# A change to a kernel

A Trainium2 kernel in raw Bass. Each change is traced through the code before it is run; then its result is given, and at the end why.

## The inputs

From the reference program:

~~~python
D_MODEL = 1024
BATCH = 1
SEQ = 512
DEPTH = 1
D_RNN = 1280
N_RNN_BLOCKS = 10
RNN_BLOCK = D_RNN // N_RNN_BLOCKS
RNN_CONV_WIDTH = 4
LRU_C = 8.0
N_HEADS = 8
HEAD_DIM = 128
D_ATTN = N_HEADS * HEAD_DIM
Q_BLOCK = 128
D_FF = 3 * D_MODEL
FFN_CONV_WIDTH = 3
RMS_EPS = 1e-6
SPLIT_SIZES = (D_RNN, D_RNN, D_ATTN, D_ATTN, D_ATTN, N_HEADS, 2 * D_MODEL)
D_IN = sum(SPLIT_SIZES)
N_MOD = 6
kernel_name = "hybrid_rglru_fox_convffn_adaln"
_drawn_inputs = setup_inputs
def setup_inputs(seed: int = 0) -> dict:
    key = jax.random.key(seed)
    ks = iter(jax.random.split(key, 40))
    nrm = lambda shape, s: jax.random.normal(next(ks), shape, jnp.float32) * s
    L = DEPTH
    a0 = jax.random.uniform(next(ks), (L, D_RNN), jnp.float32, 0.9, 0.999)
    return {
        "x": nrm((BATCH, SEQ, D_MODEL), 1.0),
        "c": nrm((BATCH, D_MODEL), 1.0),
        "w_ada": nrm((L, D_MODEL, N_MOD * D_MODEL), D_MODEL ** -0.5),
        "b_ada": nrm((L, N_MOD * D_MODEL), 0.01),
        "g_norm1": 1.0 + nrm((L, D_MODEL), 0.02),
        "w_in": nrm((L, D_MODEL, D_IN), D_MODEL ** -0.5),
        "w_rnn_conv": nrm((L, RNN_CONV_WIDTH, D_RNN), RNN_CONV_WIDTH ** -0.5),
        "b_rnn_conv": nrm((L, D_RNN), 0.01),
        "w_lru_a": nrm((L, N_RNN_BLOCKS, RNN_BLOCK, RNN_BLOCK), RNN_BLOCK ** -0.5),
        "b_lru_a": nrm((L, D_RNN), 0.01),
        "w_lru_i": nrm((L, N_RNN_BLOCKS, RNN_BLOCK, RNN_BLOCK), RNN_BLOCK ** -0.5),
        "b_lru_i": nrm((L, D_RNN), 0.01),
        "lru_lambda": jnp.log(a0) - jnp.log1p(-a0),
        "b_fgate": 3.0 + nrm((L, N_HEADS), 0.1),
        "w_proj_rnn": nrm((L, D_RNN, D_MODEL), D_RNN ** -0.5),
        "w_proj_attn": nrm((L, D_ATTN, D_MODEL), D_ATTN ** -0.5),
        "w_out": nrm((L, D_MODEL, D_MODEL), D_MODEL ** -0.5),
        "g_norm2": 1.0 + nrm((L, D_MODEL), 0.02),
        "w_ffn_up": nrm((L, D_MODEL, 2 * D_FF), D_MODEL ** -0.5),
        "w_ffn_conv": nrm((L, FFN_CONV_WIDTH, D_FF), FFN_CONV_WIDTH ** -0.5),
        "b_ffn_conv": nrm((L, D_FF), 0.01),
        "w_ffn_down": nrm((L, D_FF, D_MODEL), D_FF ** -0.5),
        "w_ada_final": nrm((D_MODEL, 2 * D_MODEL), D_MODEL ** -0.5),
        "b_ada_final": nrm((2 * D_MODEL,), 0.01),
        "g_final": 1.0 + nrm((D_MODEL,), 0.02),
    }
def setup_inputs(seed=0):
    import zlib
    import numpy as np
    out = dict(_drawn_inputs(seed))
    spreads = {}
    factors = {'b_ada': 3.691,
     'g_norm1': 5.088,
     'b_rnn_conv': 8.0,
     'b_lru_a': 35.389,
     'b_lru_i': 31.582,
     'b_fgate': 64.0,
     'g_norm2': 4.952,
     'b_ffn_conv': 37.322,
     'b_ada_final': 5.46,
     'g_final': 9.714}
    for name, (base, spread) in spreads.items():
        noise = np.random.default_rng([zlib.crc32(name.encode()), seed]).standard_normal(out[name].shape)
        drawn = base * np.exp(spread * noise) if base else spread * noise
        out[name] = __import__('jax').numpy.asarray(drawn.astype(out[name].dtype))
    for name, factor in factors.items():
        out[name] = (out[name] * factor).astype(out[name].dtype)
    return out
~~~

## The kernel

This version passes the check below. Parts that the changes do not touch are left out, as marked.

~~~python
import concourse.bass as bass
from concourse import mybir
from contextlib import ExitStack
FP32 = mybir.dt.float32
F32R = mybir.dt.float32r
BF16 = mybir.dt.bfloat16
ACT = mybir.ActivationFunctionType
ALU = mybir.AluOpType
AX_X = mybir.AxisListType.X
ds = bass.ds
P = 128
T = 512
NB = T // P
D = 1024
KD = D // P
DR = 1280
NR = DR // P
H = 8
DFF = 3 * D
NF = DFF // P
EPS = 1e-6
# ... lines 22 to 25 left out
COL_XR, COL_GR = 0, DR
# ... lines 27 to 31 left out
C_RNN = 0
C_MIX = C_RNN + NR
C_ATT = C_MIX + 2 * KD
C_PRA = C_ATT + 4 * H // 2
C_OUT = C_PRA + KD // 2
# ... lines 37 to 55 stand in the diff
                 out):
    ctx = ExitStack()
    with ctx:
        def sem(name):
            return ctx.enter_context(nc.semaphore(name))
# ... lines 61 to 63 left out
        def at(name, kb, shape, dtype=FP32):
            return nc.alloc_sbuf_tensor_at(name, shape, dtype, offset=base + int(kb * KB))
        HI, LO = 0, 1
# ... lines 67 to 69 left out
        yrnn = at("yrnn", 80, [P, 2, NR, T], F32R)
        qk = at("qk", 80, [P, 2, 2, 2, T], F32R)
        sig_a = at("sig_a", 96, [P, KD, T])
# ... lines 73 to 79 stand in the diff
        rg = at("rg", 120, [P, 2, T])
# ... lines 81 to 85 left out
        xc = at("xc", 144, [P, 2, T])
# ... lines 87 to 96 stand in the diff
        prob = at("prob", 178, [P, 2, 1280])
# ... lines 98 to 103 left out
        cv = at("cv", 144, [P, 2, T])
# ... lines 105 to 111 stand in the diff
        fl1 = at("fl1", 194, [H, T])
# ... lines 113 to 125 stand in the diff
        bfg = at("bfg", 204.125, [H, 1])
# ... lines 127 to 133 stand in the diff
        ss2, rs2 = cols(40, NB), cols(44, NB)
        ms3, rs3 = cols(48, NB), cols(52, NB)
# ... lines 136 to 149 stand in the diff
        w_pr_v = w_proj_rnn[0].rearrange("(k p) n -> p k n", p=P)
# ... lines 151 to 154 left out
        w_la_v = w_lru_a[0].rearrange("n c d -> c n d")
        w_li_v = w_lru_i[0].rearrange("n c d -> c n d")
        x_v = x[0].rearrange("(b p) d -> p b d", p=P)
        out_v = out[0].rearrange("(b p) d -> p b d", p=P)
        vec_loaded = sem("vec_loaded")
# ... lines 160 to 173 stand in the diff
        w_used = sem("w_used")
        tile0 = sem("tile0")
# ... lines 176 to 181 stand in the diff
        lam_exp = sem("lam_exp")
        ms1_sum = sem("ms1_sum")
# ... lines 184 to 199 stand in the diff
        fl_mm = sem("fl_mm")
# ... lines 201 to 236 left out
        mb_mul = sem("mb_mul")
# ... lines 238 to 246 stand in the diff
        x1n_mm = sem("x1n_mm")
# ... lines 248 to 256 left out
        h2_lo = sem("h2_lo")
# ... lines 258 to 271 left out
        o_add = sem("o_add")
# ... lines 273 to 279 left out
        def wait_from(eng, s, value):
            if not isinstance(value, int) or value > 0:
                eng.wait_ge(s, value)
# ... lines 283 to 291 left out
        def _(sp):
            def load(c0, i, src, k, n, stride=2):
                s = c0 % 2
                sp.wait_ge(w_lo, c0 + 1 + stride * i)
                sp.dma_start(wraw[:, s, 0:k * n].rearrange("p (k n) -> p k n", k=k), src)\
# ... lines 297 to 318 stand in the diff
                load(C_MIX + 2, j, cols_of(w_pr_v, P * j, P), NR, P)
                load(C_MIX + 3, j, cols_of(w_in_v, COL_MR + 2 * P + P * j, P), KD, P)
                load_ada(4 + j, cols_of(w_ada_v, 4 * T + T * j, T))
            load(C_MIX + 14, 0, cols_of(w_pr_v, 6 * P, P), NR, P)
            load(C_MIX + 15, 0, cols_of(w_pr_v, 7 * P, P), NR, P)
            def load_nF(i4):
                row = nF_dram.rearrange("(a h) t -> a (h t)", a=1)[:, ds(i4 * (T // 2), 2 * T)]
# ... lines 326 to 342 left out
            for cc in range(4):
                load(C_PRA + cc, 0, cols_of(w_pa_v, 256 * cc, 256), KD, 256)
                if cc == 1:
                    sp.wait_ge(pv_mm, H)
                    sp.wait_ge(xT_stored, 16)
                    sp.dma_start(x1T[:, :, :], xT_dram).then_inc(xT_loaded, 16)
# ... lines 349 to 354 left out
            for idx in range(10, 12):
                load_up(idx - 9)
                load_ada(idx, cols_of(w_ada_v, T * idx, T))
            with sp.Fori(3, 7) as i:
                load_up(i)
# ... lines 360 to 371 stand in the diff
                load(C_DOWN + 1, i, rows_of[:, 2:4], 2, D)
            for b in range(NB):
                for half in range(2):
                    if b == NB - 1 and half == 1:
                        sp.wait_ge(o_last, 1)
                    else:
                        sp.wait_ge(o_add, 2 * b + half + 1)
                    cs = slice(T * half, T * half + T)
                    sp.dma_start(out_v[:, b, cs], o_nat[:, b, cs]).then_inc(out_stored, 16)
            sp.wait_ge(out_stored, 16 * 2 * NB)
        @block.gpsimd
        def _(pool):
# ... lines 384 to 391 left out
            pool.tensor_copy(identb[:, :], ident[:, :]).then_inc(consts, 1)
            pool.memset(ones[:, :], 1.0).then_inc(consts, 1)
            pool.memset(onesrow[:, :], 1.0).then_inc(consts, 1)
            with pool.Fori(0, NR // 2) as i:
                for t in range(2):
                    pool.wait_ge(sig_done, 4 * i + t + 1)
                    pool.wait_ge(conv_tap, 6 * i + 3 * t + 3)
                    pool.tensor_tensor(ig[:, t], ig[:, t], xc[:, t], ALU.mult).then_inc(ix_done, 1)
                for t in range(2):
                    pool.wait_ge(gelu_done, 2 * i + t + 1)
                    pool.wait_ge(scan_done, 2 * i + t + 1)
                    pool.tensor_tensor(gl[:, t], gl[:, t], th[:, t], ALU.mult).then_inc(y_done, 1)
# ... lines 404 to 410 stand in the diff
                s = c0 % 2
                ae.wait_ge(w_loaded[s], landed(c0, i, stride))
                ae.wait_ge(w_used, c0 + 1 + stride * i)
                ae.activation(wsplit[:, s, HI, 0:n], wraw[:, s, 0:n], ACT.Copy).then_inc(w_hi, 1)
            def rows(a, r0, src, n):
# ... lines 416 to 424 stand in the diff
            rows(1, V_BA - V_ROWS_A, as_rows(b_lru_a[0]), NR)
# ... lines 426 to 459 stand in the diff
                if t == 0:
                    ae.wait_ge(tile0, first(C_RNN, i))
                else:
                    ae.wait_ge(w_used, whole(C_RNN, i))
                ae.activation(xc[:, t], ps[:, t, :], ACT.Identity,
                              scale=vec[:, ds(V_CW + 3 * NR + t + 2 * i, 1)],
                              bias=vec[:, ds(V_CB + t + 2 * i, 1)]).then_inc(conv0, 1)
            def lru_high(i):
                ae.wait_ge(lru_loaded, 32 + 32 * i)
# ... lines 469 to 472 left out
            def gates_first(i):
# ... lines 474 to 481 left out
                for t in range(2):
                    ae.activation(ig[:, t], ps[:, 6 + t, :], ACT.Sigmoid,
                                  bias=vec[:, ds(V_BI + t + 2 * i, 1)]).then_inc(sig_done, 1)
                for t in range(2):
                    ae.activation(rg[:, t], ps[:, 4 + t, :], ACT.Sigmoid,
                                  bias=vec[:, ds(V_BA + t + 2 * i, 1)]).then_inc(sig_done, 1)
            def gates_exp(i, pair=(0, 1)):
                for t in pair:
                    ae.wait_ge(sig_done, 4 * i + 3 + t)
                    for dst, col, fn in ((av, sp_m8, ACT.Exp), (ev, sp_m16, ACT.Exp), (th, sp_p8, ACT.Tanh)):
                        ae.activation(dst[:, t], rg[:, t], fn, scale=col[:, ds(2 * i + t, 1)])\
                          .then_inc(exp_done, 1)
            def gates_sqrt(i):
                for t in range(2):
# ... lines 496 to 503 stand in the diff
                    gates_exp(i - 1)
                conv_first(i, 1)
                hi(C_RNN + 2, i)
# ... lines 507 to 623 left out
            for cc in range(4):
                hi(C_OUT + 1 + cc)
                for t in range(2):
# ... lines 627 to 629 left out
                    ae.activation(sq2[:, t], x1T[:, jt], ACT.Square).then_inc(sq_done, 1)
# ... lines 631 to 633 left out
            ae.activation(rs2, ss2, ACT.Sqrt).then_inc(ms2_sqrt, 1)
            hi(C_UP + 1)
            for k in range(KD):
                ae.wait_ge(h2_tmp, k + 1)
# ... lines 638 to 643 stand in the diff
                    n = 2 * (c0 - C_DOWN) + u
                    ae.wait_ge(act_done, n + 1 + 4 * i)
                    ae.activation(act_s[:, 2 * (c0 % 2) + u, HI], act[:, n + 4 * i], ACT.Copy)\
                      .then_inc(act_hi, 1)
            def up_step(i, following, weights=True):
                if weights:
                    hi(C_UP + 1, i)
                for t in range(2):
# ... lines 652 to 656 left out
                    ae.activation(cv[:, t], ps[:, t, :], ACT.Identity,
                                  scale=vec[:, ds(V_FW + 2 * NF + t + 2 * i, 1)],
                                  bias=vec[:, ds(V_FB + t + 2 * i, 1)]).then_inc(fconv0, 1)
# ... lines 660 to 672 left out
            for b in range(NB):
                for half in range(2):
                    n = 2 * b + half
                    ae.wait_ge(x2_add, n + 1)
                    ae.activation(sqe[:, b, half], x2[:, b, T * half:T * half + T], ACT.Square,
                                  accum_out=ss3[:, n:n + 1]).then_inc(ms3_sum, 1)
                ae.wait_ge(ms3_mean, 2 * b + 2)
                ae.activation(rs3[:, b:b + 1], ms3[:, b:b + 1], ACT.Sqrt).then_inc(ms3_sqrt, 1)
        @block.vector
        def _(ve):
            F = FP32
            def lo(c0, i=0, n=2048, stride=2):
                s = c0 % 2
                ve.wait_ge(w_hi, c0 + 1 + stride * i)
# ... lines 687 to 719 stand in the diff
                ins.then_inc(lam_step, 1)
                n += 1
                ve.wait_ge(lam_step, n)
            ve.wait_ge(lam_exp, 1)
# ... lines 724 to 731 left out
            lam_do(ve.tensor_tensor(lam_p, lam_p, lam_t, ALU.mult))
            lam_do(ve.tensor_scalar(lam_u, lam, -1.0, 0.0, ALU.mult, ALU.max))
            lam_do(ve.tensor_tensor(lam_p, lam_p, lam_u, ALU.add))
# ... lines 735 to 772 stand in the diff
            def conv(i, t):
                ve.wait_ge(conv0, 2 * i + t + 1)
                for d in range(1, 4):
                    if d > 1:
                        ve.wait_ge(conv_tap, 6 * i + 3 * t + d - 1)
                    ve.scalar_tensor_tensor(xc[:, t, d:T], ps[:, t, 0:T - d],
                                            vec[:, ds(V_CW + (3 - d) * NR + t + 2 * i, 1)], xc[:, t, d:T],
                                            ALU.mult, ALU.add).then_inc(conv_tap, 1)
            def xr_split(i, t):
                wait_from(ve, gate_mm, 4 * i)
                ve.wait_ge(conv_tap, 6 * i + 3 * t + 3)
                ve.tensor_copy(xrs[:, t, HI], xc[:, t]).then_inc(xr_part, 1)
# ... lines 785 to 797 left out
            def recur(i, t):
                ve.wait_ge(sqrt_done, 2 * i + t + 1)
                ve.wait_ge(ix_done, 2 * i + t + 1)
                ve.tensor_tensor(ig[:, t], ev[:, t], ig[:, t], ALU.mult).then_inc(u_done, 1)
# ... lines 802 to 804 left out
            def y_split(i, t):
                ve.wait_ge(y_done, 2 * i + t + 1)
                ve.tensor_copy(yrnn[:, HI, 2 * i + t], gl[:, t]).then_inc(y_part, 1)
                ve.wait_ge(y_part, 4 * i + 2 * t + 1)
# ... lines 809 to 815 stand in the diff
                    decay(i - 1, 0)
# ... lines 817 to 821 left out
                if inner:
                    recur(i - 1, 0)
                    recur(i - 1, 1)
                    y_split(i - 1, 0)
# ... lines 826 to 831 stand in the diff
                ve.wait_ge(sigr_done, j + 1)
                ve.wait_ge(w_used, whole(c0, i))
                ve.tensor_tensor(merged_a[:, j], ps[:, 2 if c0 != C_MIX + 15 else 3, :], merged_a[:, j], ALU.mult)\
# ... lines 835 to 1026 left out
            def up_step(i, following, idx=None, weights=True):
                if weights:
                    lo(C_UP + 1, i)
                for t in range(2):
# ... lines 1031 to 1033 left out
                    for d in range(1, 3):
                        if d > 1:
                            ve.wait_ge(fconv_tap, 4 * i + 2 * t + d - 1)
                        ve.scalar_tensor_tensor(cv[:, t, d:T], ps[:, t, 0:T - d],
                                                vec[:, ds(V_FW + (2 - d) * NF + t + 2 * i, 1)],
                                                cv[:, t, d:T], ALU.mult, ALU.add).then_inc(fconv_tap, 1)
                following(i)
                for t in range(2):
# ... lines 1042 to 1045 left out
                        ve.wait_ge(w_used, whole(C_UP + 1, i))
# ... lines 1047 to 1065 stand in the diff
                down_lo(C_DOWN + 2, i)
            down_lo(C_END - 1)
            def gate_y(b):
                for half in range(2):
                    n, cs = 2 * b + half, slice(T * half, T * half + T)
                    ve.wait_ge(down_mm, n + 1)
                    ve.tensor_tensor(x2[:, b, cs], ps[:, n, :], bc[:, 0, cs], ALU.mult).then_inc(x2_mul, 1)
                for half in range(2):
# ... lines 1074 to 1080 stand in the diff
                    gate_y(b + 1)
                ve.wait_ge(ms3_sum, 2 * b + 2)
                ve.tensor_tensor(ms3[:, b:b + 1], ss3[:, 2 * b:2 * b + 1], ss3[:, 2 * b + 1:2 * b + 2], ALU.add)\
# ... lines 1084 to 1088 left out
                ve.reciprocal(rs3[:, b:b + 1], rs3[:, b:b + 1]).then_inc(rs3_done, 1)
# ... lines 1090 to 1099 stand in the diff
            def mm3(dst, lhs, rhs, start, stop):
                te.matmul(dst, lhs(LO), rhs(HI), start=start, stop=False)
                te.matmul(dst, lhs(HI), rhs(LO), start=False, stop=False)
# ... lines 1103 to 1107 left out
            def project(c0, x_, bank, t, n=256, kk=KD, ready=None):
                for k in range(kk):
                    if ready:
                        ready(k)
                    ins = mm3(ps[:, bank, :], w_tile(c0 % 2, k, t, n), features(x_, k), k == 0, k == kk - 1)
                return ins
            def project2(c0, x_, bank, ready):
                for k in range(KD):
                    ready(k)
                    for t in range(2):
                        ins = mm3(ps[:, bank + t, :], w_tile(c0 % 2, k, t, 256), features(x_, k),
# ... lines 1119 to 1140 stand in the diff
                if k >= 4:
                    te.wait_ge(xT_copied, k - 3)
                for b in range(NB):
# ... lines 1144 to 1165 stand in the diff
                for t in range(2):
# ... lines 1167 to 1170 left out
            def rnn_step(i, peeled=False):
                te.wait_ge(w_lo, whole(C_RNN, i))
                if peeled:
                    project2(C_RNN, h, 0, lambda k: te.wait_ge(h_lo, k + 1))
                else:
                    te.wait_ge(conv_tap, 6 * i)
                    project(C_RNN, h, 0, 0).then_inc(tile0, 1)
# ... lines 1178 to 1189 left out
            def proj_rnn(c0, bank, i=0, y_ready=None):
                te.wait_ge(w_lo, whole(c0, i))
                project(c0, yrnn, bank, 0, P, NR, y_ready).then_inc(w_used, 1)
            te.wait_ge(conv_tap, 3 * NR)
            gate_mr(C_MIX, 0)
            gate_mr(C_MIX + 1, 1)
            te.wait_ge(gelu_done, NR)
            te.wait_ge(fw_lo, 1)
            for k in range(KD):
                ins = mm3(ps[0:H, 3, :], lambda part: fws[:, part, k], features(h, k), k == 0, k == KD - 1)
            ins.then_inc(fl_mm, 1)
# ... lines 1201 to 1213 stand in the diff
            te.wait_ge(fl_step, 6)
            for b in range(NB):
                ins = te.transpose(ps[:, 1, H * b:H * b + H], nF[:, P * b:P * b + P], ident[0:H, 0:H])
            ins.then_inc(nFq_mm, 1)
# ... lines 1218 to 1222 left out
            def v_proj(i):
                te.wait_ge(w_lo, whole(C_ATT + 2, i, 4))
                s = C_ATT % 2
                for b in range(NB):
                    if b % 2 == 0:
                        te.wait_ge(att_lo, 3 + b // 2 + 6 * i)
                    for k in range(KD):
                        ins = mm3(ps[:, b // 2, 256 * (b % 2):256 * (b % 2) + 256],
# ... lines 1231 to 1334 left out
            def x1_transposes(half, blocks=range(NB)):
                for b in blocks:
                    for j in range(4):
                        ins = te.transpose(ps[:, 4 + b, P * j:P * j + P], x1T[:, 4 * half + j, P * b:P * b + P],
# ... lines 1339 to 1358 left out
            for b in range(NB):
                ins = te.matmul(ps[:, 2, b:b + 1], sqacc[:, P * b:P * b + P], ones[:, 0:1], start=True, stop=True)
# ... lines 1361 to 1365 left out
            def up_step(i, peeled=False):
                te.wait_ge(w_lo, whole(C_UP, i))
                if peeled:
                    project2(C_UP, h, 0, lambda k: te.wait_ge(h2_lo, k + 1))
# ... lines 1370 to 1377 left out
            up_step(0, peeled=True)
# ... lines 1379 to 1387 stand in the diff
                return mm3(ps[:, 2 * b + half, :], lambda part: act_s[:, 2 * s + u, part, P * b:P * b + P],
                           lambda part: wsplit[:, s, part, D * u + T * half:D * u + T * half + T], start, stop)
            def down_chunk(c0, i=0, start=False):
                te.wait_ge(w_lo, whole(c0, i))
                te.wait_ge(act_lo, 2 * (c0 - C_DOWN) + 2 + 4 * i)
# ... lines 1393 to 1399 stand in the diff
                            ins = down_half(c0 % 2, u, b, half, start and u == 0, False)
                ins.then_inc(w_used, 1)
# ... lines 1402 to 1435 left out
~~~

## The check

Each version is built for the chip and then run in the instruction-level simulator with its race detector on. The run must end, and the outputs must be finite and agree with the reference within bounds. A version can fail by a data race, a semaphore race, a deadlock, NaN or inf, wrong values, a read of memory that it has not written, or a refusal by the build. The simulator fills memory that was never written with NaN and refuses most reads of bytes that still belong to an earlier tile.

## Change 1, to the kernel above

~~~diff
--- before.py
+++ after.py
@@ -37,19 +37,19 @@
 C_UP = C_OUT + KD // 2
 C_DOWN = C_UP + NF
 C_END = C_DOWN + NF // 2
-V_C, V_BADA = 0, KD
-V_G1 = V_BADA + 8 * KD
+V_BADA = 0
+V_G1 = V_BADA + 5 * KD
 V_CW = V_G1 + KD
 V_ROWS_A = V_CW + 4 * NR
 V_CB = V_ROWS_A
 V_BA, V_BI, V_LAM = V_CB + NR, V_CB + 2 * NR, V_CB + 3 * NR
 V_G2 = V_LAM + NR
-V_GF = V_G2 + KD
-V_ROWS_B = V_GF + KD
+V_ROWS_B = V_G2 + KD
 V_FW = V_ROWS_B
 V_FB = V_FW + 3 * NF
 V_END = V_FB + NF
-M_SH1, M_SC1, M_GT1, M_SH2, M_SC2, M_GT2, M_SHF, M_SCF = (KD * v for v in range(8))
+M_SH1, M_SC1, M_GT1, M_SH2, M_SC2 = (KD * v for v in range(5))
+N_COLS, N_START = 10, 4
 def hybrid_block(nc, x, c, w_ada, b_ada, g_norm1, w_in, w_rnn_conv, b_rnn_conv, w_lru_a, b_lru_a,
                  w_lru_i, b_lru_i, lru_lambda, b_fgate, w_proj_rnn, w_proj_attn, w_out, g_norm2,
                  w_ffn_up, w_ffn_conv, b_ffn_conv, w_ffn_down, w_ada_final, b_ada_final, g_final,
@@ -73,7 +73,6 @@
         x1T = at("x1T", 80, [P, KD, T])
         act = at("act", 80, [P, NF, T])
         x_nat = at("x_nat", 112, [P, NB, D])
-        xs_nat = at("xs_nat", 128, [P, NB, D])
         xT_out = at("xT_out", 80, [P, KD, T])
         yatt = at("yatt", 112, [P, 2, H, T], F32R)
         x1_nat = at("x1_nat", 128, [P, NB, D])
@@ -87,10 +86,14 @@
         xrs = at("xrs", 148, [P, 2, 2, T], F32R)
         lru_raw = at("lru_raw", 156, [P, 2, 2, P])
         lru_w = at("lru_w", 180, [P, 2, 2, 2, P], F32R)
-        sq1 = at("sq1", 144, [P, D])
+        sq1 = at("sq1", 96, [P, NB, D])
+        ada_first = at("ada_first", 128, [P, 6, 4, T])
         ada_raw = at("ada_raw", 160, [P, 2, 4, T])
         ada_acc = at("ada_acc", 176, [P, T])
+        ada_diag = at("ada_diag", 178, [P, T])
         htmp = at("htmp", 180, [P, 2, T])
+        diag1 = at("diag1", 184, [P, T])
+        cact_rows = at("cact_rows", 188, [P, KD, P])
         merged_a = at("merged_a", 144, [P, KD, T])
         pt = at("pt", 160, [P, 2, 1280], F32R)
         vh = at("vh", 170, [P, 2, NB, 2 * P], F32R)
@@ -105,7 +108,8 @@
         gg = at("gg", 148, [P, 2, T])
         act_s = at("act_s", 160, [P, 4, 2, T], F32R)
         sqe = at("sqe", 144, [P, NB, 2, T])
-        bc = at("bc", 176, [P, 3, D])
+        bc = at("bc", 178, [P, 3, D])
+        g_rows = at("g_rows", 190, [P, D])
         o_nat = at("o_nat", 80, [P, NB, D])
         x2 = at("x2", 96, [P, NB, D])
         nF = at("nF", 192, [H, T])
@@ -113,13 +117,12 @@
         fl2 = at("fl2", 196, [H, T])
         onesrow = at("onesrow", 198, [H, T])
         vrows = at("vrows", 192, [P, 3, P])
-        fin_rows = at("fin_rows", 194, [3 * KD, P])
         ident = at("ident", 200, [P, P])
         ones = at("ones", 200.5, [P, P])
         identb = at("identb", 201, [P, P], BF16)
         maskb = at("maskb", 201.25, [P, P], BF16)
         vec = at("vec", 201.5, [P, V_END])
-        mod = at("mod", 203, [P, 8 * KD])
+        mod = at("mod", 203, [P, 5 * KD])
         fw = at("fw", 203.25, [P, KD, H])
         fws = at("fws", 203.5, [P, 2, KD, H], F32R)
         nFq = at("nFq", 204, [P, NB, H])
@@ -127,7 +130,7 @@
         small = at("small", 204.25, [P, 160])
         def cols(a, n):
             return small[:, a:a + n]
-        cact, csig = cols(0, KD), cols(8, KD)
+        cact, csig, ccol = cols(0, KD), cols(8, KD), cols(152, KD)
         gs1 = cols(16, KD)
         gs2 = cols(24, KD)
         ss1, rs1 = cols(32, NB), cols(36, NB)
@@ -136,14 +139,12 @@
         lam_a, lam_e, lam_t, lam_u, lam_p = (cols(56 + NR * j, NR) for j in range(5))
         sp_m8, sp_m16, sp_p8 = (cols(106 + NR * j, NR) for j in range(3))
         ss3 = cols(136, 2 * NB)
-        fin_cols = at("fin_cols", 205, [P, 3 * KD])
         nmx = at("nmx", 205.125, [P, 2, NB])
         psum_row = at("psum_row", 205.25, [P, 2, NB])
         rsum = at("rsum", 205.375, [P, 2, NB])
         ps = ctx.enter_context(nc.psum_tensor("ps", [P, 8, T], FP32))
         xT_dram = nc.dram_tensor("xT_dram", [P, KD, T], FP32).ap()
         nF_dram = nc.dram_tensor("nF_dram", [H, T], FP32).ap()
-        fin_dram = nc.dram_tensor("fin_dram", [3 * KD, P], FP32).ap()
         w_in_v = w_in[0].rearrange("(k p) n -> p k n", p=P)
         w_ada_v = w_ada[0].rearrange("(k p) n -> p k n", p=P)
         w_adf_v = w_ada_final.rearrange("(k p) n -> p k n", p=P)
@@ -160,14 +161,15 @@
         small_loaded = sem("small_loaded")
         x_loaded = [sem(f"x_loaded{b}") for b in range(NB)]
         w_loaded = [sem(f"w_loaded{s}") for s in range(RING)]
+        c_loaded = sem("c_loaded")
+        ada_first_loaded = [sem(f"ada_first_loaded{n}") for n in range(2 * N_START)]
         ada_loaded = [sem(f"ada_loaded{s}") for s in range(2)]
         lru_loaded = sem("lru_loaded")
         xT_stored = sem("xT_stored")
         xT_loaded = sem("xT_loaded")
         nF_stored = sem("nF_stored")
         nF_loaded = sem("nF_loaded")
-        fin_stored = sem("fin_stored")
-        fin_loaded = sem("fin_loaded")
+        bc_loaded = sem("bc_loaded")
         out_stored = sem("out_stored")
         w_hi = sem("w_hi")
         w_lo = sem("w_lo")
@@ -176,6 +178,7 @@
         consts = sem("consts")
         vec_mm = sem("vec_mm")
         vec_ok = sem("vec_ok")
+        cact_row = sem("cact_row")
         csig_done = sem("csig_done")
         cact_done = sem("cact_done")
         lam_step = sem("lam_step")
@@ -184,16 +187,18 @@
         ms1_mean = sem("ms1_mean")
         ms1_sqrt = sem("ms1_sqrt")
         rs1_done = sem("rs1_done")
-        xs_done = sem("xs_done")
+        diag1_done = sem("diag1_done")
+        rs1_mm = sem("rs1_mm")
         xT_mm = sem("xT_mm")
         xT_copied = sem("xT_copied")
-        xsT_mm = sem("xsT_mm")
         gs_done = sem("gs_done")
         h_tmp = sem("h_tmp")
         h_hi = sem("h_hi")
         h_lo = sem("h_lo")
         ada_part = sem("ada_part")
         ada_mm = sem("ada_mm")
+        ada_pick = sem("ada_pick")
+        ada_sum = sem("ada_sum")
         ada_out = sem("ada_out")
         fw_hi = sem("fw_hi")
         fw_lo = sem("fw_lo")
@@ -238,9 +243,7 @@
         mb_add = sem("mb_add")
         mb_hi = sem("mb_hi")
         mb_lo = sem("mb_lo")
-        fin_done = sem("fin_done")
-        fin_mm = sem("fin_mm")
-        fin_row = sem("fin_row")
+        bc_done = sem("bc_done")
         x1_done = sem("x1_done")
         sq_done = sem("sq_done")
         sq_added = sem("sq_added")
@@ -297,22 +300,37 @@
                   .then_inc(w_loaded[s], 16)
             def load_ada(idx, src):
                 for s in range(2):
-                    wait_from(sp, ada_part, 8 * idx + 4 * s - 4)
+                    sp.wait_ge(ada_part, 8 * idx + 4 * s - 20)
                     sp.dma_start(ada_raw[:, s], src[:, 4 * s:4 * s + 4, :]).then_inc(ada_loaded[s], 16)
             def cols_of(v, col, n):
                 return v[:, :, ds(col, n)]
-            for idx in range(2):
-                load_ada(idx, cols_of(w_ada_v, T * idx, T))
+            def load_first(n):
+                if n >= 6:
+                    sp.wait_ge(ada_mm, 1)
+                sp.dma_start(ada_first[:, n % 6],
+                             cols_of(w_ada_v, T * (n // 2), T)[:, 4 * (n % 2):4 * (n % 2) + 4, :])\
+                  .then_inc(ada_first_loaded[n], 16)
+            sp.dma_start(ccol, c[0].rearrange("(k p) -> p k", p=P)).then_inc(c_loaded, 16)
+            load_first(0)
+            load_first(1)
             for b in range(NB):
                 sp.dma_start(x_nat[:, b], x_v[:, b]).then_inc(x_loaded[b], 16)
-            for idx in range(2, 4):
-                load_ada(idx, cols_of(w_ada_v, T * idx, T))
-            with sp.Fori(0, NR // 2) as i:
+            for n in range(2, 6):
+                load_first(n)
+            load(C_RNN, 0, cols_of(w_in_v, COL_XR, 256), KD, 256)
+            load_first(6)
+            load_first(7)
+            load(C_RNN + 1, 0, cols_of(w_in_v, COL_GR, 256), KD, 256)
+            def load_lru(blocks):
+                sp.dma_start(lru_raw[:, 0], w_la_v[:, blocks, :]).then_inc(lru_loaded, 16)
+                sp.dma_start(lru_raw[:, 1], w_li_v[:, blocks, :]).then_inc(lru_loaded, 16)
+            sp.wait_ge(ada_part, 8)
+            load_lru(ds(0, 2))
+            with sp.Fori(1, NR // 2) as i:
                 load(C_RNN, i, cols_of(w_in_v, COL_XR + 256 * i, 256), KD, 256)
                 load(C_RNN + 1, i, cols_of(w_in_v, COL_GR + 256 * i, 256), KD, 256)
                 sp.wait_ge(lru_lo, 1 + i)
-                sp.dma_start(lru_raw[:, 0], w_la_v[:, ds(2 * i, 2), :]).then_inc(lru_loaded, 16)
-                sp.dma_start(lru_raw[:, 1], w_li_v[:, ds(2 * i, 2), :]).then_inc(lru_loaded, 16)
+                load_lru(ds(2 * i, 2))
             load(C_MIX, 0, cols_of(w_in_v, COL_MR, P), KD, P)
             load(C_MIX + 1, 0, cols_of(w_in_v, COL_MR + P, P), KD, P)
             with sp.Fori(0, KD - 2) as j:
@@ -360,12 +378,6 @@
                 load_ada(9 + i, cols_of(w_adf_v, T * i - 3 * T, T))
             with sp.Fori(7, NF // 2) as i:
                 load_up(i)
-            sp.wait_ge(fin_row, 1)
-            sp.dma_start(fin_dram, fin_rows[:, :]).then_inc(fin_stored, 16)
-            sp.wait_ge(fin_stored, 16)
-            sp.dma_start(bc[:, :, :].rearrange("p v d -> p (v d)"),
-                         fin_dram.rearrange("(a r) n -> a (r n)", a=1).broadcast_to([P, 3 * D]))\
-              .then_inc(fin_loaded, 16)
             with sp.Fori(0, NF // 4) as i:
                 rows_of = w_dn_v[:, ds(4 * i, 4), :]
                 load(C_DOWN, i, rows_of[:, 0:2], 2, D)
@@ -404,7 +416,7 @@
             for n in range(2 * NB - 1):
                 b, cs = n // 2, slice(T * (n % 2), T * (n % 2) + T)
                 pool.wait_ge(o_mul, n + 1)
-                pool.tensor_tensor(o_nat[:, b, cs], o_nat[:, b, cs], bc[:, 2, cs], ALU.add).then_inc(o_add, 1)
+                pool.tensor_tensor(o_nat[:, b, cs], o_nat[:, b, cs], bc[:, 1, cs], ALU.add).then_inc(o_add, 1)
         @block.scalar
         def _(ae):
             def hi(c0, i=0, n=2048, stride=2):
@@ -416,9 +428,7 @@
                 ae.dma_start(vrows[r0:r0 + n, a], src).then_inc(vec_loaded, 16)
             def as_rows(v):
                 return v.rearrange("(r p) -> r p", p=P)
-            rows(0, V_C, as_rows(c[0]), KD)
-            rows(0, V_BADA, as_rows(b_ada[0]), 6 * KD)
-            rows(0, V_BADA + 6 * KD, as_rows(b_ada_final), 2 * KD)
+            rows(0, V_BADA, as_rows(b_ada[0])[0:5 * KD], 5 * KD)
             rows(0, V_G1, as_rows(g_norm1[0]), KD)
             rows(0, V_CW, w_rnn_conv[0].rearrange("t (r p) -> (t r) p", p=P), 4 * NR)
             rows(1, V_CB - V_ROWS_A, as_rows(b_rnn_conv[0]), NR)
@@ -426,34 +436,34 @@
             rows(1, V_BI - V_ROWS_A, as_rows(b_lru_i[0]), NR)
             rows(1, V_LAM - V_ROWS_A, as_rows(lru_lambda[0]), NR)
             rows(1, V_G2 - V_ROWS_A, as_rows(g_norm2[0]), KD)
-            rows(1, V_GF - V_ROWS_A, as_rows(g_final), KD)
             rows(2, V_FW - V_ROWS_B, w_ffn_conv[0].rearrange("t (r p) -> (t r) p", p=P), 3 * NF)
             rows(2, V_FB - V_ROWS_B, as_rows(b_ffn_conv[0]), NF)
             ae.dma_start(fw[:, :, :], w_in_v[:, :, COL_FL:COL_FL + H]).then_inc(small_loaded, 16)
             ae.dma_start(bfg[:, :], b_fgate[0].rearrange("(h a) -> h a", a=1)).then_inc(small_loaded, 16)
-            ae.wait_ge(vec_ok, 1)
-            ae.activation(csig, vec[:, V_C:V_C + KD], ACT.Sigmoid).then_inc(csig_done, 1)
-            ae.wait_ge(lam_step, 1)
-            ae.activation(lam_e, lam_a, ACT.Exp).then_inc(lam_exp, 1)
+            ae.wait_ge(c_loaded, 16)
+            ae.activation(csig, ccol, ACT.Sigmoid).then_inc(csig_done, 1)
             for b in range(NB):
                 ae.wait_ge(x_loaded[b], 16)
-                wait_from(ae, ms1_sum, b)
-                ae.activation(sq1[:, :], x_nat[:, b], ACT.Square, accum_out=ss1[:, b:b + 1])\
+                ae.activation(sq1[:, b], x_nat[:, b], ACT.Square, accum_out=ss1[:, b:b + 1])\
                   .then_inc(ms1_sum, 1)
-            ae.wait_ge(ms1_mean, 1)
-            ae.activation(rs1, ss1, ACT.Sqrt).then_inc(ms1_sqrt, 1)
             for k in range(KD):
                 ae.wait_ge(xT_mm, k + 1)
                 ae.activation(xT_out[:, k], ps[:, 2 + k % 4, :], ACT.Copy).then_inc(xT_copied, 1)
             ae.wait_ge(xT_copied, KD)
             ae.dma_start(xT_dram, xT_out[:, :, :]).then_inc(xT_stored, 16)
+            ae.wait_ge(ms1_mean, 1)
+            ae.activation(rs1, ss1, ACT.Sqrt).then_inc(ms1_sqrt, 1)
+            ae.wait_ge(lam_step, 1)
+            ae.activation(lam_e, lam_a, ACT.Exp).then_inc(lam_exp, 1)
             ae.wait_ge(small_loaded, 32)
             ae.activation(fws[:, HI].rearrange("p k h -> p (k h)"),
                           fw[:, :, :].rearrange("p k h -> p (k h)"), ACT.Copy).then_inc(fw_hi, 1)
             hi(C_RNN)
+            hi(C_RNN + 1)
             for k in range(KD):
                 ae.wait_ge(h_tmp, k + 1)
-                ae.activation(h[:, HI, k], htmp[:, k % 2], ACT.Copy).then_inc(h_hi, 1)
+                ae.activation(h[:, HI, k], htmp[:, k % 2], ACT.Identity,
+                              bias=mod[:, M_SH1 + k:M_SH1 + k + 1]).then_inc(h_hi, 1)
             def conv_first(i, t):
                 wait_from(ae, xr_part, 4 * i + 2 * t - 2)
                 wait_from(ae, ix_done, 2 * i + t - 1)
@@ -496,8 +506,8 @@
                     ae.wait_ge(q_done, 2 * i + t + 1)
                     ae.activation(ev[:, t], ev[:, t], ACT.Sqrt).then_inc(sqrt_done, 1)
             def rnn_step(i, inner=True):
-                hi(C_RNN + 1, i)
                 if inner:
+                    hi(C_RNN + 1, i)
                     gates_first(i - 1)
                 conv_first(i, 0)
                 if inner:
@@ -638,6 +648,12 @@
                 ae.activation(h[:, HI, k], htmp2[:, k % 2], ACT.Identity,
                               bias=mod[:, M_SH2 + k:M_SH2 + k + 1]).then_inc(h2_hi, 1)
             x1_rows(1)
+            ae.wait_ge(h2_lo, KD)
+            for dst, src in ((bc[:, 0], b_ada[:, 5 * D:6 * D]),
+                             (bc[:, 1:3].rearrange("p v d -> p (v d)"),
+                              b_ada_final.rearrange("(a n) -> a n", a=1)),
+                             (g_rows[:, :], g_final.rearrange("(a n) -> a n", a=1))):
+                ae.dma_start(dst, src.broadcast_to([P, src.shape[1]])).then_inc(bc_loaded, 16)
             def down_hi(c0, i=0):
                 hi(c0, i)
                 for u in range(2):
@@ -687,33 +703,65 @@
                 ve.tensor_tensor(wsplit[:, s, LO, 0:n], wraw[:, s, 0:n],
                                  wsplit[:, s, HI, 0:n].bitcast(F), ALU.subtract).then_inc(w_lo, 1)
             def ada(idx):
-                wait_from(ve, ada_mm, idx)
+                first_ones = isinstance(idx, int) and idx < N_START
+                if not (first_ones and idx == 2):
+                    ve.wait_ge(ada_mm, idx)
                 for k in range(KD):
-                    if k % 4 == 0:
-                        ve.wait_ge(ada_loaded[k // 4], 16 + 16 * idx)
-                    w = ada_raw[:, k // 4, k % 4]
+                    if first_ones:
+                        if k % 4 == 0:
+                            ve.wait_ge(ada_first_loaded[2 * idx + k // 4], 16)
+                        w = ada_first[:, (2 * idx + k // 4) % 6, k % 4]
+                    else:
+                        if k % 4 == 0:
+                            ve.wait_ge(ada_loaded[k // 4], 16 * (idx - N_START) + 16)
+                        w = ada_raw[:, k // 4, k % 4]
                     if k == 0:
                         ve.tensor_scalar(ada_acc[:, :], w, cact[:, 0:1], None, ALU.mult)\
                           .then_inc(ada_part, 1)
                     else:
-                        ve.wait_ge(ada_part, 8 * idx + k)
+                        ve.wait_ge(ada_part, 8 * (idx - 2) + k)
                         ve.scalar_tensor_tensor(ada_acc[:, :], w, cact[:, k:k + 1], ada_acc[:, :],
                                                 ALU.mult, ALU.add).then_inc(ada_part, 1)
             def ada_store(idx):
                 ve.wait_ge(ada_mm, idx + 1)
-                ve.tensor_tensor(mod[:, ds(4 * idx, 4)], ps[:, 6, 0:4], vec[:, ds(V_BADA + 4 * idx, 4)],
-                                 ALU.add).then_inc(ada_out, 1)
+                ve.tensor_tensor(ada_diag[:, :].rearrange("p (j n) -> p j n", j=4),
+                                 ps[:, 6, :].rearrange("p (j n) -> p j n", j=4),
+                                 ident[:, :].rearrange("p (a n) -> p a n", a=1).broadcast_to([P, 4, P]),
+                                 ALU.mult).then_inc(ada_pick, 1)
+                ve.wait_ge(ada_pick, idx + 1)
+                m = mod[:, ds(4 * idx, 4)]
+                ve.tensor_reduce(m, ada_diag[:, :].rearrange("p (j n) -> p j n", j=4), AX_X, ALU.add)\
+                  .then_inc(ada_sum, 1)
+                ve.wait_ge(ada_sum, idx + 1)
+                ve.tensor_tensor(m, m, vec[:, ds(V_BADA + 4 * idx, 4)], ALU.add).then_inc(ada_out, 1)
+            def ada_store_row(idx):
+                ve.wait_ge(ada_mm, idx + 1)
+                row = bc[:, :, :].rearrange("p v d -> p (v d)")[:, ds(T * idx - T * N_COLS, T)]
+                ve.tensor_tensor(row, ps[:, 6, :], row, ALU.add).then_inc(ada_out, 1)
             ve.sem_inc(w_lo, RING)
             ve.sem_inc(lru_lo, 1)
+            ve.wait_ge(csig_done, 1)
+            ve.tensor_tensor(cact, ccol, csig, ALU.mult).then_inc(cact_done, 1)
+            ve.wait_ge(cact_done, 1)
+            ve.wait_ge(consts, 6)
+            for k in range(KD):
+                ve.tensor_scalar(cact_rows[:, k], ones[:, :], cact[:, k:k + 1], None, ALU.mult)\
+                  .then_inc(cact_row, 1)
             ve.wait_ge(vec_mm, 1)
             ve.tensor_copy(vec[:, :], ps[:, 0, 0:V_END]).then_inc(vec_ok, 1)
             ve.wait_ge(vec_ok, 1)
             lam = vec[:, V_LAM:V_LAM + NR]
             ve.scalar_tensor_tensor(lam_a, lam, -1.0, lam, ALU.mult, ALU.min).then_inc(lam_step, 1)
-            ve.wait_ge(csig_done, 1)
-            ve.tensor_tensor(cact, vec[:, V_C:V_C + KD], csig, ALU.mult).then_inc(cact_done, 1)
-            ve.wait_ge(cact_done, 1)
-            ada(0)
+            ada_store(0)
+            ve.wait_ge(ms1_sum, NB)
+            ve.tensor_scalar(ss1, ss1, 1.0 / D, EPS, ALU.mult, ALU.add).then_inc(ms1_mean, 1)
+            ve.wait_ge(ms1_sqrt, 1)
+            ve.reciprocal(rs1, rs1).then_inc(rs1_done, 1)
+            ve.wait_ge(rs1_done, 1)
+            for b in range(NB):
+                ve.tensor_scalar(diag1[:, P * b:P * b + P], ident[:, :], rs1[:, b:b + 1], None, ALU.mult)\
+                  .then_inc(diag1_done, 1)
+            ada(2)
             n = 1
             def lam_do(ins):
                 nonlocal n
@@ -735,38 +783,29 @@
             lam_do(ve.tensor_scalar(sp_m8, lam_p, -LRU_C, None, ALU.mult))
             lam_do(ve.tensor_scalar(sp_m16, lam_p, -2 * LRU_C, None, ALU.mult))
             lam_do(ve.tensor_scalar(sp_p8, lam_p, LRU_C, None, ALU.mult))
-            ada(1)
-            ada_store(0)
-            ve.wait_ge(ms1_sum, NB)
-            ve.tensor_scalar(ss1, ss1, 1.0 / D, EPS, ALU.mult, ALU.add).then_inc(ms1_mean, 1)
-            ve.wait_ge(ms1_sqrt, 1)
-            ve.reciprocal(rs1, rs1).then_inc(rs1_done, 1)
-            ve.wait_ge(rs1_done, 1)
-            for b in range(NB):
-                ve.tensor_scalar(xs_nat[:, b], x_nat[:, b], rs1[:, b:b + 1], None, ALU.mult)\
-                  .then_inc(xs_done, 1)
             ada_store(1)
-            ada(2)
+            ada_store(2)
             ve.wait_ge(fw_hi, 1)
             ve.tensor_tensor(fws[:, LO].rearrange("p k h -> p (k h)"), fw[:, :, :].rearrange("p k h -> p (k h)"),
                              fws[:, HI].rearrange("p k h -> p (k h)").bitcast(F), ALU.subtract).then_inc(fw_lo, 1)
             lo(C_RNN)
             ada(3)
-            ada_store(2)
+            lo(C_RNN + 1)
             ada_store(3)
             ve.wait_ge(ada_out, 4)
             ve.scalar_tensor_tensor(gs1, mod[:, M_SC1:M_SC1 + KD], 1.0, vec[:, V_G1:V_G1 + KD],
                                     ALU.add, ALU.mult).then_inc(gs_done, 1)
             ve.wait_ge(gs_done, 1)
+            ve.wait_ge(rs1_mm, 1)
+            ve.wait_ge(xT_copied, KD)
             def h_low(k):
                 ve.wait_ge(h_hi, k + 1)
-                ve.tensor_tensor(h[:, LO, k], htmp[:, k % 2], h[:, HI, k].bitcast(F), ALU.subtract)\
-                  .then_inc(h_lo, 1)
+                ve.scalar_tensor_tensor(h[:, LO, k], htmp[:, k % 2], mod[:, M_SH1 + k:M_SH1 + k + 1],
+                                        h[:, HI, k].bitcast(F), ALU.add, ALU.subtract).then_inc(h_lo, 1)
             for k in range(KD):
-                ve.wait_ge(xsT_mm, k + 1)
                 wait_from(ve, h_lo, k - 1)
-                ve.tensor_scalar(htmp[:, k % 2], ps[:, 2 + k % 4, :], gs1[:, k:k + 1],
-                                 mod[:, M_SH1 + k:M_SH1 + k + 1], ALU.mult, ALU.add).then_inc(h_tmp, 1)
+                ve.scalar_tensor_tensor(htmp[:, k % 2], xT_out[:, k], gs1[:, k:k + 1], ps[:, 7, :],
+                                        ALU.mult, ALU.mult).then_inc(h_tmp, 1)
                 if k:
                     h_low(k - 1)
             h_low(KD - 1)
@@ -809,7 +848,8 @@
                 ve.tensor_tensor(yrnn[:, LO, 2 * i + t], gl[:, t], yrnn[:, HI, 2 * i + t].bitcast(F),
                                  ALU.subtract).then_inc(y_part, 1)
             def rnn_step(i, inner=True):
-                lo(C_RNN + 1, i)
+                if inner:
+                    lo(C_RNN + 1, i)
                 conv(i, 0)
                 xr_split(i, 0)
                 if inner:
@@ -826,6 +866,7 @@
                     y_split(i - 1, 1)
             rnn_step(0, inner=False)
             ve.wait_ge(xT_stored, 16)
+            ve.wait_ge(h_tmp, KD)
             with ve.Fori(1, NR // 2) as i:
                 rnn_step(i)
             def gate_product(j, c0, i=0):
@@ -1047,19 +1088,15 @@
                     ve.tensor_tensor(act[:, 2 * i + t], gg[:, t], ps[:, 2 + t, :], ALU.mult)\
                       .then_inc(act_done, 1)
                 if idx is not None:
-                    ada_store(idx)
+                    ada_store_row(idx)
             up_step(0, lambda i: lo(C_UP + 2, i), weights=False)
+            ve.wait_ge(bc_loaded, 48)
             with ve.Fori(1, 7) as i:
                 up_step(i, lambda i: lo(C_UP + 2, i), 9 + i)
             ve.wait_ge(ada_out, 16)
-            ve.tensor_copy(fin_cols[:, 0:KD], mod[:, M_GT2:M_GT2 + KD]).then_inc(fin_done, 1)
-            ve.scalar_tensor_tensor(fin_cols[:, KD:2 * KD], mod[:, M_SCF:M_SCF + KD], 1.0,
-                                    vec[:, V_GF:V_GF + KD], ALU.add, ALU.mult).then_inc(fin_done, 1)
-            ve.tensor_copy(fin_cols[:, 2 * KD:3 * KD], mod[:, M_SHF:M_SHF + KD]).then_inc(fin_done, 1)
+            ve.scalar_tensor_tensor(bc[:, 2], bc[:, 2], 1.0, g_rows[:, :], ALU.add, ALU.mult).then_inc(bc_done, 1)
             with ve.Fori(7, NF // 2 - 1) as i:
                 up_step(i, lambda i: lo(C_UP + 2, i))
-            ve.wait_ge(fin_mm, 1)
-            ve.tensor_copy(fin_rows[:, :], ps[0:3 * KD, 7, 0:P]).then_inc(fin_row, 1)
             up_step(NF // 2 - 1, lambda i: down_lo(C_DOWN))
             with ve.Fori(0, NF // 4 - 1) as i:
                 down_lo(C_DOWN + 1, i)
@@ -1074,7 +1111,7 @@
                     n, cs = 2 * b + half, slice(T * half, T * half + T)
                     ve.wait_ge(x2_mul, n + 1)
                     ve.tensor_tensor(x2[:, b, cs], x2[:, b, cs], x1_nat[:, b, cs], ALU.add).then_inc(x2_add, 1)
-            ve.wait_ge(fin_loaded, 16)
+            ve.wait_ge(bc_done, 1)
             gate_y(0)
             for b in range(NB):
                 if b + 1 < NB:
@@ -1090,10 +1127,10 @@
                 ve.wait_ge(rs3_done, b + 1)
                 for half in range(2):
                     cs = slice(T * half, T * half + T)
-                    ve.scalar_tensor_tensor(o_nat[:, b, cs], x2[:, b, cs], rs3[:, b:b + 1], bc[:, 1, cs],
+                    ve.scalar_tensor_tensor(o_nat[:, b, cs], x2[:, b, cs], rs3[:, b:b + 1], bc[:, 2, cs],
                                             ALU.mult, ALU.mult).then_inc(o_mul, 1)
             ve.wait_ge(o_mul, 2 * NB)
-            ve.tensor_tensor(o_nat[:, NB - 1, T:D], o_nat[:, NB - 1, T:D], bc[:, 2, T:D], ALU.add)\
+            ve.tensor_tensor(o_nat[:, NB - 1, T:D], o_nat[:, NB - 1, T:D], bc[:, 1, T:D], ALU.add)\
               .then_inc(o_last, 1)
         @block.tensor
         def _(te):
@@ -1119,22 +1156,26 @@
                                   k == 0, k == KD - 1)
                         if k == KD - 1:
                             ins.then_inc(tile0 if t == 0 else w_used, 1)
-            def ada_columns(idx):
-                te.wait_ge(ada_part, 8 * idx + 8)
+            def ada_total(idx):
+                te.wait_ge(ada_part, 8 * (idx - 2) + 8)
+                te.wait_ge(ada_out, idx)
+                te.matmul(ps[:, 6, :], ones[:, :], ada_acc[:, :], start=True, stop=True).then_inc(ada_mm, 1)
+            def ada_whole(idx):
                 wait_from(te, ada_out, idx)
-                for j in range(4):
-                    ins = te.matmul(ps[:, 6, j:j + 1], ada_acc[:, P * j:P * j + P], ones[:, 0:1],
-                                    start=True, stop=True)
+                for k in range(KD):
+                    if k % 4 == 0:
+                        te.wait_ge(ada_first_loaded[2 * idx + k // 4], 16)
+                    ins = te.matmul(ps[:, 6, :], cact_rows[:, k], ada_first[:, 2 * idx + k // 4, k % 4],
+                                    start=k == 0, stop=k == KD - 1)
                 ins.then_inc(ada_mm, 1)
             te.sem_inc(w_used, RING)
-            te.wait_ge(consts, 6)
-            te.wait_ge(vec_loaded, 16 * 13)
+            te.wait_ge(cact_row, KD)
+            ada_whole(0)
+            te.wait_ge(vec_loaded, 16 * 10)
             te.transpose(ps[:, 0, 0:V_ROWS_A], vrows[0:V_ROWS_A, 0], ident[0:V_ROWS_A, 0:V_ROWS_A])
             nb_, nc_ = V_ROWS_B - V_ROWS_A, V_END - V_ROWS_B
             te.transpose(ps[:, 0, V_ROWS_A:V_ROWS_B], vrows[0:nb_, 1], ident[0:nb_, 0:nb_])
             te.transpose(ps[:, 0, V_ROWS_B:V_END], vrows[0:nc_, 2], ident[0:nc_, 0:nc_]).then_inc(vec_mm, 1)
-            ada_columns(0)
-            ada_columns(1)
             for b in range(NB):
                 te.wait_ge(x_loaded[b], 16)
             for k in range(KD):
@@ -1144,22 +1185,11 @@
                     ins = te.transpose(ps[:, 2 + k % 4, P * b:P * b + P], x_nat[:, b, P * k:P * k + P],
                                        ident[:, :])
                 ins.then_inc(xT_mm, 1)
-            def xs_transposes(k):
-                if k < 4:
-                    te.wait_ge(xT_copied, k + 5)
-                else:
-                    te.wait_ge(h_tmp, k - 3)
-                for b in range(NB):
-                    ins = te.transpose(ps[:, 2 + k % 4, P * b:P * b + P], xs_nat[:, b, P * k:P * k + P],
-                                       ident[:, :])
-                ins.then_inc(xsT_mm, 1)
-            te.wait_ge(xs_done, NB)
-            for k in range(4):
-                xs_transposes(k)
-            ada_columns(2)
-            ada_columns(3)
-            for k in range(4, KD):
-                xs_transposes(k)
+            te.wait_ge(diag1_done, NB)
+            te.matmul(ps[:, 7, :], ones[:, :], diag1[:, :], start=True, stop=True).then_inc(rs1_mm, 1)
+            ada_whole(1)
+            ada_total(2)
+            ada_total(3)
             def rnn_gates(i):
                 te.wait_ge(lru_lo, 2 + i)
                 wait_from(te, sig_done, 4 * i)
@@ -1201,13 +1231,13 @@
             proj_rnn(C_MIX + 2, 2, 0, lambda k: te.wait_ge(y_part, 2 * k + 2))
             te.wait_ge(sigr_done, 2)
             gate_mr(C_MIX + 3, 0)
-            ada_columns(4)
+            ada_total(4)
             with te.Fori(1, KD - 2) as j:
                 te.wait_ge(mixa_done, j)
                 proj_rnn(C_MIX + 2, 2, j)
                 te.wait_ge(sigr_done, j + 2)
                 gate_mr(C_MIX + 3, 0, j)
-                ada_columns(4 + j)
+                ada_total(4 + j)
             te.wait_ge(mixa_done, KD - 2)
             proj_rnn(C_MIX + 14, 2)
             proj_rnn(C_MIX + 15, 3)
@@ -1379,9 +1409,7 @@
             te.wait_ge(x1n_done, 2 * NB)
             with te.Fori(1, 7) as i:
                 up_step(i)
-                ada_columns(9 + i)
-            te.wait_ge(fin_done, 3)
-            te.transpose(ps[0:3 * KD, 7, 0:P], fin_cols[:, :], ident[:, :]).then_inc(fin_mm, 1)
+                ada_total(9 + i)
             with te.Fori(7, NF // 2) as i:
                 up_step(i)
             def down_half(s, u, b, half, start, stop):
@@ -1393,7 +1421,7 @@
                 for u in range(2):
                     for b in (2, 3, 0, 1):
                         if start and u == 0 and b == 2:
-                            te.wait_ge(fin_row, 1)
+                            te.wait_ge(ada_out, 16)
                         if start and u == 0 and b == 0:
                             te.wait_ge(act_done, NF)
                         for half in range(2):
~~~

### Trace

1. The hunks in order:
   - Constants: `V_*` shrinks, with `mod` columns for idx 0 to 9 only; `N_COLS, N_START = 10, 4`.
   - Buffers: `xs_nat` and the `fin_*` buffers go. `sq1` moves to 96. `ada_first` (128), `ada_diag` (178), `diag1` (184), `cact_rows` (188), `g_rows` (190) and `ccol` are new. `bc` moves to 178.
   - Semaphores: `c_loaded`, `ada_first_loaded[8]`, `bc_loaded`, `cact_row`, `diag1_done`, `rs1_mm`, `ada_pick`, `ada_sum` and `bc_done` are new.
   - Sync: `load_first`, the shifted wait in `load_ada`, and `load_lru(ds(0, 2))` behind `ada_part` 8; the final-row round trip goes.
   - GpSimd: `bc[:, 1]` for the final add.
   - Scalar: three row loads fewer, `csig` from `ccol`, a new order around `rs1`, `hi(C_RNN + 1)` moved early, the shift added through a bias, and broadcast loads into `bc` and `g_rows`.
   - Vector: `ada`, `ada_store`, `ada_store_row`, `cact_rows`, `diag1`, and `htmp` from `xT_out` times bank 7.
   - Tensor: `ada_whole`, `ada_total` in bank 6, `rs1` broadcast in bank 7; the scaled transposes go.

2. Vector columns. Section A is 40 + 8 + 40 = 88 rows. Section B is 30 + 10 + 8 = 48. Section C is 96. `V_END` is 232, or 928 bytes, so `vec` ends near 202.41, before `mod` at 203. The rows DMAs left are b_ada, g_norm1, conv, CB, BA, BI, LAM, G2, FW and FB: ten, matching `te.wait_ge(vec_loaded, 16 * 10)`. `ccol` is `small` columns 152 to 159 of 160. These close.

3. Byte map of the start, in KB. `xT_out` is 80–96, `sq1` 96–112, `x_nat` 112–128. `ada_first` holds 6 × 4 × 512 × 4 bytes = 48 KB, so 128–176. Slot n starts at 128 + 8n: slot 2 is 144–152, slot 3 is 152–160, slots 4 and 5 are 160–176. `ada_acc` is 176–178, `ada_diag` 178–180, `htmp` 180–184, `diag1` 184–186, `cact_rows` 188–192, `vrows` 192–193.5. The start-up tiles themselves do not collide, but `ada_raw` (160), `xc` (144), `xrs` (148) and `lru_raw` (156) overlay `ada_first`.

4. Does reuse of slots 0 and 1 hold? `load_first(6)` waits `ada_mm` 1, the increment on the last matmul of `ada_whole(0)`, which read slots 0 and 1. The Trainium skill's tensor page says matmuls complete in program order, so that wait covers all eight. Closed.

5. `ada_raw` over slots 4 and 5: `load_ada(4)` waits 8·4 − 20 = 12 and then 16. `ada(2)` makes counts 1 to 8 and `ada(3)` makes 9 to 16, so `ada(2)` has finished with the slots. For idx 5 the waits are 20 and 24, the ends of the halves of `ada(4)`. Reader side: `ada_loaded` 16·(idx − 4) + 16 is 16 for idx 4. Closed.

6. `lru_raw` over slot 3. It is `[P, 2, 2, P]`, 2 KB, bytes 156–158. Slot 3 has four 2 KB rows: k%4 = 2 lies at 152 + 4 = 156 to 158. That is exactly the tile `ada_first[:, 3, 2]`, which `ada_whole(1)` reads at k = 6 (`2 * idx + k // 4` = 3). Is the new DMA held until that read is done? The lines are `sp.wait_ge(ada_part, 8)` and then `load_lru(ds(0, 2))`.

7. What does `ada_part` 8 imply? Its first eight increments come from Vector's `ada(2)`. That call skips its `ada_mm` wait: `if not (first_ones and idx == 2)`. It waits on `ada_first_loaded[4]` and `[5]` and its own chain. Before it, Vector has waited on `ada_mm` 1 (in `ada_store(0)`), `ms1_sum`, `ms1_sqrt` and `rs1_done`, and has issued the `diag1` writes. The first Vector wait on `ada_mm` 2 is in `ada_store(1)`, after `ada(2)`.

8. Tensor side: `te.wait_ge(diag1_done, NB)`, the bank 7 matmul, then `ada_whole(1)`, whose end gives `ada_mm` 2. After `diag1_done` reaches 4, Vector runs `ada(2)` while Tensor runs `ada_whole(1)`; neither waits for the other.

9. Could earlier Sync waits cover it? Sync has waited `ada_mm` 1 in `load_first(6)` and (7), and `w_lo` 1 and 2 for the two weight loads, which `ve.sem_inc(w_lo, RING)` meets at the start. None reaches `ada_mm` 2. `x_loaded` and the rest are not waited on by Sync. The DMA write into 156–158 and the Tensor read at k = 6 are therefore unordered.

10. The same place has a second pair. The DMA of `load_first(3)` writes slot 3 and signals `ada_first_loaded[3]`, waited on only by Tensor inside `ada_whole(1)`. The Trainium skill's DMA page says each engine's increment lands only after that engine's earlier writes; `load_first(4)` and `(5)` follow on the same queue and the same 16 engines, and `ada_part` 8 comes after Vector's waits for their full counts, so the `lru_raw` load is ordered after that write.

11. `xc` and `xrs` over slots 2 and 3: both are written after `tile0`, and Tensor reaches `rnn_step(0)` only after `ada_whole(1)`. Those close.

12. Bank 6 chain: `ada_whole(1)` waits `ada_out` 1, `ada_total(2)` waits `ada_out` 2 and `ada_part` 8, and `ada(3)` waits `ada_mm` 3 before overwriting `ada_acc`. Vector calls `ada_store(1)` and `ada_store(2)` before `ada(3)`. No cycle appears. Bank 6 holds equal rows on all partitions; the product with `ident` and a reduce picks element p, so `mod` is right.

13. `h`: bank 7 holds `rs1` per token after ones-times-diagonal, `xT_out` is complete by `xT_copied` KD, and both parts add the same shift. `ve.wait_ge(h_tmp, KD)` precedes the later writes over 80. Scalar's `rs1` root waits `ms1_mean`, which Vector issues independently. Closed.

14. End: `bc` is 178–190, clear of `ada_acc`, and `g_rows` 190–194. Idx 10 and 11 fill `bc[:, 0]`, 12 and 13 shift, 14 and 15 scale; `bc_loaded` 48 covers three loads before the first `ada_store_row(10)`. `bc_done` precedes the output use. The down projection waits `ada_out` 16 for bank 6. These close.

15. Weighing: values and progress look sound in the printed lines. The one fault is the first `lru_raw` load against the Tensor read of `ada_first[:, 3, 2]`. No printed wait orders the load after that Tensor read on any schedule, though timing may leave the data intact. A detector that goes by ordering should report a data race in SBUF.

Verdict before the run: it fails with a data race (chance of passing: 12 in 100).

### Result

The version was refused by the build.

~~~text
ValueError: Your last dimension for in_c ap.ap=[[1, 128], [128, 8]] isn't contiguous! This results in O(n) DMAs for 1 element each. Fix or silence with `dma_start(..., allow_slow_non_contiguous=True)` or `with nc.allow_non_contiguous_dma(reason=...)`, which add [1, 1] padding
  line 1461, in kernel: hybrid_block(nc, *args)
  line 294, in hybrid_block: @block.sync
  line 313, in _: sp.dma_start(ccol, c[0].rearrange("(k p) -> p k", p=P)).then_inc(c_loaded, 16)
~~~

## Trying a fix

The message names the load of `ccol`. Its source `c[0].rearrange("(k p) -> p k", p=P)` has the pattern [[1, 128], [128, 8]]: 128 partitions at step 1, then 8 elements at step 128, so 1024 descriptors of one element. The change set this off when it took `c` out of `vrows`. This repair is to load `c` with a contiguous last dimension and still deliver it before the long wait on `vec_loaded`. Eight rows of 128 do that, and Tensor transposes them in the still idle bank 1 before `ada_whole(0)`. Vector copies them into `ccol`. The other changed loads end in contiguous runs. Separately, steps 6 to 9 found that `load_lru(ds(0, 2))` races with `ada_first[:, 3, 2]`; `ada_mm` 2 replaces `ada_part` 8 there, since it ends that read.

~~~diff
--- before.py
+++ after.py
@@ -95,4 +95,5 @@
         diag1 = at("diag1", 184, [P, T])
         cact_rows = at("cact_rows", 188, [P, KD, P])
+        c_rows = at("c_rows", 193.5, [KD, P])
         merged_a = at("merged_a", 144, [P, KD, T])
         pt = at("pt", 160, [P, 2, 1280], F32R)
@@ -163,4 +164,6 @@
         w_loaded = [sem(f"w_loaded{s}") for s in range(RING)]
         c_loaded = sem("c_loaded")
+        ccol_mm = sem("ccol_mm")
+        ccol_done = sem("ccol_done")
         ada_first_loaded = [sem(f"ada_first_loaded{n}") for n in range(2 * N_START)]
         ada_loaded = [sem(f"ada_loaded{s}") for s in range(2)]
@@ -311,5 +314,5 @@
                              cols_of(w_ada_v, T * (n // 2), T)[:, 4 * (n % 2):4 * (n % 2) + 4, :])\
                   .then_inc(ada_first_loaded[n], 16)
-            sp.dma_start(ccol, c[0].rearrange("(k p) -> p k", p=P)).then_inc(c_loaded, 16)
+            sp.dma_start(c_rows[:, :], c[0].rearrange("(k p) -> k p", p=P)).then_inc(c_loaded, 16)
             load_first(0)
             load_first(1)
@@ -325,5 +328,5 @@
                 sp.dma_start(lru_raw[:, 0], w_la_v[:, blocks, :]).then_inc(lru_loaded, 16)
                 sp.dma_start(lru_raw[:, 1], w_li_v[:, blocks, :]).then_inc(lru_loaded, 16)
-            sp.wait_ge(ada_part, 8)
+            sp.wait_ge(ada_mm, 2)
             load_lru(ds(0, 2))
             with sp.Fori(1, NR // 2) as i:
@@ -441,5 +444,5 @@
             ae.dma_start(fw[:, :, :], w_in_v[:, :, COL_FL:COL_FL + H]).then_inc(small_loaded, 16)
             ae.dma_start(bfg[:, :], b_fgate[0].rearrange("(h a) -> h a", a=1)).then_inc(small_loaded, 16)
-            ae.wait_ge(c_loaded, 16)
+            ae.wait_ge(ccol_done, 1)
             ae.activation(csig, ccol, ACT.Sigmoid).then_inc(csig_done, 1)
             for b in range(NB):
@@ -741,4 +744,6 @@
             ve.sem_inc(w_lo, RING)
             ve.sem_inc(lru_lo, 1)
+            ve.wait_ge(ccol_mm, 1)
+            ve.tensor_copy(ccol, ps[:, 1, 0:KD]).then_inc(ccol_done, 1)
             ve.wait_ge(csig_done, 1)
             ve.tensor_tensor(cact, ccol, csig, ALU.mult).then_inc(cact_done, 1)
@@ -1170,4 +1175,7 @@
                 ins.then_inc(ada_mm, 1)
             te.sem_inc(w_used, RING)
+            te.wait_ge(consts, 6)
+            te.wait_ge(c_loaded, 16)
+            te.transpose(ps[:, 1, 0:KD], c_rows[:, :], ident[0:KD, 0:KD]).then_inc(ccol_mm, 1)
             te.wait_ge(cact_row, KD)
             ada_whole(0)
~~~

The source rows are now contiguous, and the chain DMA, transpose, copy, sigmoid, product runs one way, so no cycle appears. `c_rows` takes 193.5 to 194, between the end of `vrows` and `fl1`; a left-out tile there is unlikely. Bank 1 is next written after `cact_row`, which follows the copy. `ada_mm` 2 needs only loads already issued. The build had stopped early, so a fault in the broadcasts or the moved buffers could still show; that is the main weight against passing. Chance of passing: 72 in 100.

The patched version passed the check.

The pass confirms that the row load, transpose and copy get through the build and the simulator; the patched version was not run on a chip. The patch cures the refusal. No run tested the wait on `ada_mm` alone. The first `lru_raw` load gives up its overlap with `ada_whole(1)`. The forecast's "needs only loads already issued" is false: Scalar's ten row loads, `ada_out` 1 and `diag1_done` 4 also come first. The forecast's look at `c_rows` passes over two printed tiles on the same bytes, `nF` at 192 to 194 and `g_rows` at 190 to 194. The load of `g_rows` comes after `ae.wait_ge(h2_lo, KD)`; the lines that write `nF` are left out, so for that tile the order rests on lines not shown.

## Why change 1 failed

The rule that decides the case comes from the message: in raw Bass, without `allow_slow_non_contiguous=True` or the context manager, `dma_start` rejects a last dimension that is not contiguous. The Trainium skill's DMA page gives the cost behind it, one descriptor per element, and advises a contiguous last dimension. Before the change, `rows(0, V_C, as_rows(c[0]), KD)` and the transpose of `vrows` protected this load.

On a chip. The build refuses this version, so no program exists and nothing reaches a chip.

The trace in hindsight. No step examined the source of the new load. Step 1 only says that `ccol` is new and that `csig` comes from it, and step 2 checks only where `ccol` sits in `small`. That its source was an acceptable DMA pattern was assumed.

Steps 6 to 9 hold by the printed lines: `lru_raw` at 156 to 158 is exactly `ada_first[:, 3, 2]`, and `ada_part` 8 does not imply `ada_mm` 2. The build stopped before any run could report that race, and the patched version does not have it. Step 15 is false where it calls the race the one fault, and the verdict named a race where the build refused first. Step 11 holds as well: the writes to `xc` and `xrs` come after `tile0`, which follows `ada_whole(1)` in tensor order.

To carry over. When a change loads a DRAM vector directly as columns instead of as rows plus a transpose, work out the last [step, count] pair of the DMA source; in raw Bass, a step above 1 with a count above 1 is refused unless the call passes `allow_slow_non_contiguous=True` or stands inside `nc.allow_non_contiguous_dma`.
